# A change to a kernel

A Trainium2 kernel in raw Bass. Each change is traced through the code before it is run; then its result is given, and at the end why.

## The inputs

From the reference program:

~~~python
D_MODEL = 1024
BATCH = 1
SEQ = 1024
DEPTH = 1
DEC_BATCH = 8
DEC_SEQ = 4
PAST_LEN = 8192
PAGE_SIZE = 128
D_A = D_MODEL // 2
H_A = 4
DK = D_A // H_A
DV = D_A // H_A
D_B = D_MODEL - D_A
POOL_WINDOWS = (2, 4, 8, 16)
POOL_GROUP = D_B // len(POOL_WINDOWS)
POOL_HIST = max(POOL_WINDOWS) - 1
D_MIX = D_A + D_B
D_IN = 4 * D_A + D_B
CHUNK = 64
N_EXPERTS = 32
TOP_K = 4
D_FF = 1024
SWIGLU_LIMIT = 7.0
SWIGLU_ALPHA = 1.702
EPS = 1e-6
kernel_name = "hymba_hgrn2_pool_moe_adaln_step"
_drawn_inputs = setup_inputs
def setup_inputs(seed: int = 0) -> dict:
    key = jax.random.key(seed)
    ks = jax.random.split(key, 24)
    f32 = jnp.float32
    nrm = lambda k, shp, s: jax.random.normal(k, shp, f32) * s
    return {
        "x_prompt": nrm(ks[0], (BATCH, SEQ, D_MODEL), 1.0),
        "x_sample": nrm(ks[1], (DEC_BATCH, DEC_SEQ, D_MODEL), 1.0),
        "state_hgrn": nrm(ks[2], (DEPTH, DEC_BATCH, H_A, DK, DV), 0.5),
        "state_pool": nrm(ks[3], (DEPTH, DEC_BATCH, POOL_HIST, D_B), 1.0),
        "c_prompt": nrm(ks[4], (BATCH, D_MODEL), 1.0),
        "c_sample": nrm(ks[5], (DEC_BATCH, D_MODEL), 1.0),
        "w_ada": nrm(ks[6], (DEPTH, D_MODEL, 6 * D_MODEL), 0.5 * D_MODEL ** -0.5),
        "b_ada": nrm(ks[7], (DEPTH, 6 * D_MODEL), 0.02),
        "norm1": 1.0 + nrm(ks[8], (DEPTH, D_MODEL), 0.02),
        "norm2": 1.0 + nrm(ks[9], (DEPTH, D_MODEL), 0.02),
        "w_in": nrm(ks[10], (DEPTH, D_MODEL, D_IN), D_MODEL ** -0.5),
        "lower_bounds": nrm(ks[11], (DEPTH + 1, D_A), 0.5),
        "hgrn_norm": 1.0 + nrm(ks[12], (DEPTH, H_A, DV), 0.02),
        "w_pool": nrm(ks[13], (DEPTH, len(POOL_WINDOWS), POOL_GROUP, POOL_GROUP), POOL_GROUP ** -0.5),
        "pool_scale": 1.0 + nrm(ks[14], (DEPTH, D_B), 0.1),
        "w_out": nrm(ks[15], (DEPTH, D_MIX, D_MODEL), D_MIX ** -0.5),
        "w_router": nrm(ks[16], (DEPTH, D_MODEL, N_EXPERTS), D_MODEL ** -0.5),
        "b_router": nrm(ks[17], (DEPTH, N_EXPERTS), 0.01),
        "w_gu": nrm(ks[18], (DEPTH, N_EXPERTS, D_MODEL, 2 * D_FF), D_MODEL ** -0.5),
        "b_gu": nrm(ks[19], (DEPTH, N_EXPERTS, 2 * D_FF), 0.02),
        "w_down": nrm(ks[20], (DEPTH, N_EXPERTS, D_FF, D_MODEL), D_FF ** -0.5),
        "b_down": nrm(ks[21], (DEPTH, N_EXPERTS, D_MODEL), 0.02),
        "final_norm": 1.0 + nrm(ks[22], (D_MODEL,), 0.02),
    }
def setup_inputs(seed=0):
    import zlib
    import numpy as np
    out = dict(_drawn_inputs(seed))
    spreads = {}
    factors = {'norm1': 3.156,
     'norm2': 3.0,
     'hgrn_norm': 5.531,
     'b_router': 20.056,
     'b_gu': 8.0,
     'b_down': 42.403,
     'final_norm': 7.897}
    for name, (base, spread) in spreads.items():
        noise = np.random.default_rng([zlib.crc32(name.encode()), seed]).standard_normal(out[name].shape)
        drawn = base * np.exp(spread * noise) if base else spread * noise
        out[name] = __import__('jax').numpy.asarray(drawn.astype(out[name].dtype))
    for name, factor in factors.items():
        out[name] = (out[name] * factor).astype(out[name].dtype)
    return out
~~~

## The kernel

This version passes the check below. Parts that the changes do not touch are left out, as marked.

~~~python
from contextlib import ExitStack
import concourse.bass as bass
from concourse import mybir
F32 = mybir.dt.float32
F32R = mybir.dt.float32r
BF16 = mybir.dt.bfloat16
I32 = mybir.dt.int32
U32 = mybir.dt.uint32
ALU = mybir.AluOpType
ACT = mybir.ActivationFunctionType
AX = mybir.AxisListType.X
P = 128
# ... lines 13 to 29 left out
FF = 1024
FT = FF // P
# ... lines 32 to 65 left out
def mixing(nc, a, scratch, out, keep):
    s = Signals(nc, "mix")
    with ExitStack() as ctx:
# ... lines 69 to 143 left out
        S = sb("S", [P, HW])
# ... lines 145 to 398 left out
        def _(pe):
# ... lines 400 to 542 left out
            def project_out_sample(t):
                pe.wait_ge(s["oT"], t + 1)
                pe.wait_ge(s["pool_y"], t + 1)
                W = D // H
# ... lines 547 to 736 left out
        def _(act):
# ... lines 738 to 750 left out
            def norm_in_sample():
                act.wait_ge(s["rows_n"], 16 * (2 + NB))
                quarter = slice(NS, 2 * NS)
# ... lines 754 to 756 left out
            def split_weights(panel, units=range(KT // 2)):
# ... lines 758 to 760 left out
                for u in units:
                    act.activation(fq[:, panel, 0, 2 * u:2 * u + 2, :], raw[:, 2 * u:2 * u + 2, :], ACT.Copy).then_inc(s["fq_hi"], 1)
# ... lines 763 to 765 left out
            def high_part(n, T):
# ... lines 767 to 772 left out
                for half, bank in enumerate(turn_ps(n)):
                    act.wait_ge(s["hT_ps"], 2 * n + half + 1)
                    act.activation(dst[:, half * 4:half * 4 + 4, 0, at:at + T], bank[:, 0:4 * T].rearrange("p (k t) -> p k t", k=4), ACT.Copy).then_inc(s["h_hi"], 1)
            def high_raw(n, T):
                if n:
                    act.wait_ge(s["hT_out"], 16 * n)
                for half, bank in enumerate(turn_ps(n)):
                    act.wait_ge(s["h_lo"], 2 * n + half + 1)
                    act.activation(hTf[:, half * 4 * T:(half + 1) * 4 * T], bank[:, 0:4 * T], ACT.Copy).then_inc(s["h_raw"], 1)
# ... lines 782 to 806 left out
            def keep_v(t):
                act.wait_ge(s["v_mm"], t + 1)
                act.wait_ge(s["carried"], t + 1)
                act.activation(vx[:, :, HIST:HIST + P], X3[:, :].rearrange("p (h t) -> p h t", h=H), ACT.Copy).then_inc(s["vx"], 1)
            def keep_row():
                act.wait_ge(s["sam_mm"], 1)
                act.activation(sample["row0"], X2[:, 0:P], ACT.Copy).then_inc(s["row_s"], 1)
            def keep_v_sample(t):
                act.wait_ge(s["v_mm"], t + 1)
                act.activation(vxs[:, :, :, HIST:HIST + TS], X2[:, 0:H * NS].rearrange("p (h b t) -> p h b t", h=H, b=NB), ACT.Copy)
                act.activation(vtc, X2[:, 0:H * NS], ACT.Copy).then_inc(s["vtc"], 1)
            def keep_hist():
                act.wait_ge(s["hist_ps"], 1)
                act.activation(vxs[:, :, :, 0:HIST], X3[:, 0:H * NB * HIST].rearrange("p (h b t) -> p h b t", h=H, b=NB), ACT.Copy).then_inc(s["vx"], 1)
            def keep_i_sample():
                act.wait_ge(s["sam_mm"], 2)
                for m in range(H):
                    last = act.activation(sample["v"][0:NS, m * P:(m + 1) * P], X3[m * NS:(m + 1) * NS, 0:P], ACT.Copy)
# ... lines 825 to 830 left out
            def keep_i(t):
                act.wait_ge(s["i_mm"], t + 1)
                act.activation(v[:, :], X2[:, :], ACT.Copy).then_inc(s["v"], 1)
# ... lines 834 to 836 left out
            def k_rows(t, T, bank):
                act.wait_ge(s["kT_ps"], t + 1)
                act.activation(of(T)["kT"][0:T, :], bank[0:T, :], ACT.Copy).then_inc(s["kT"], 1)
# ... lines 840 to 847 left out
            def o_cols(t, T):
                act.wait_ge(s["oT_ps"], t + 1)
                act.activation(of(T)["mixT"][:, 0:H * T], T0[:, 0:H * T], ACT.Copy).then_inc(s["oT"], 1)
# ... lines 851 to 859 left out
            def h2_low(t, T):
                act.wait_ge(s["h2T_ps"], 2 * t + 1)
                act.activation(h2T[:, 0:4 * T], T0[:, 0:4 * T], ACT.Copy).then_inc(s["h2T_lo"], 1)
# ... lines 863 to 903 left out
            for p in range(2, EARLY):
                store_mod(p)
                act.wait_ge(s["spread"], p + 1)
                act.activation(add1[:, (p - 2) * 512:(p - 1) * 512], ada_ps[p][:, :], ACT.Copy).then_inc(s["add1"], 1)
# ... lines 908 to 968 left out
            act.activation(row_p[:, :], X2[:, :], ACT.Copy).then_inc(s["vrow"], 1)
            act.wait_ge(s["vrow_ps"], 2)
            act.activation(row_s, X0[0:NS, :], ACT.Copy).then_inc(s["vrow"], 1)
# ... lines 972 to 983 left out
        def _(dve):
# ... lines 985 to 999 left out
            def norm_in(n, T):
                col = 6 + n % 2
                invert(rs, T, col, 1, "1", n + 1)
                for half in range(2):
                    cut = slice(half * 512, (half + 1) * 512)
                    row = xs[n % 2][:, cut]
                    dve.scalar_tensor_tensor(out=row, in0=row, scalar=rs[:, col:col + 1], in1=mul1[:, cut], op0=ALU.mult, op1=ALU.mult).then_inc(s["h0"], 1)
                    dve.wait_ge(s["h0"], 2 * n + half + 1)
                    dve.tensor_tensor(row, row, add1[:, cut], ALU.add).then_inc(s["h1"], 1)
# ... lines 1009 to 1011 left out
            def norm_in_sample():
# ... lines 1013 to 1018 left out
                for half in range(2):
                    cut = slice(half * 512, (half + 1) * 512)
                    dve.scalar_tensor_tensor(out=xs_in[:, cut], in0=xs_in[:, cut], scalar=r, in1=mul_in[:, cut], op0=ALU.mult, op1=ALU.mult).then_inc(s["h0"], 1)
                    dve.wait_ge(s["h0"], 2 * TILES + half + 1)
                    dve.tensor_tensor(xs_in[:, cut], xs_in[:, cut], add_in[:, cut], ALU.add).then_inc(s["h1"], 1)
            def split_weights(panel, units=range(KT // 2)):
                raw = (w_v, w_i)[panel]
                for u in units:
                    dve.wait_ge(s["fq_hi"], panel * 4 + u + 1)
                    cut = slice(2 * u, 2 * u + 2)
                    dve.tensor_tensor(fq[:, panel, 1, cut, :], raw[:, cut, :], fq[:, panel, 0, cut, :].bitcast(F32), ALU.subtract).then_inc(s["fq_lo"], 1)
            def low(n, T):
                dst, at = part_of(n, T)
                for half, bank in enumerate(turn_ps(n)):
                    dve.wait_ge(s["h_hi"], 2 * n + half + 1)
                    cut = slice(half * 4, half * 4 + 4)
                    dve.tensor_tensor(dst[:, cut, 1, at:at + T], bank[:, 0:4 * T].rearrange("p (k t) -> p k t", k=4),
                                      dst[:, cut, 0, at:at + T].bitcast(F32), ALU.subtract).then_inc(s["h_lo"], 1)
# ... lines 1037 to 1109 left out
            def residual(t, j):
# ... lines 1111 to 1114 left out
                cut = slice(j * 512, (j + 1) * 512)
                dve.tensor_tensor(h2[:, cut], (X0, X1)[j][:, :], gate1[:, cut], ALU.mult).then_inc(s["half"], 1)
                dve.wait_ge(s["half"], 4 * t + j + 1)
                last = dve.tensor_tensor(xr[:, cut], xr[:, cut], h2[:, cut], ALU.add)
# ... lines 1119 to 1125 left out
            def residual_sample():
                W = D // H
                dve.wait_ge(s["out_mm"], 2 * TILES + 2)
                for g in range(H):
                    cut = slice(g % 2 * W, g % 2 * W + W)
                    dve.tensor_tensor(h2_s[:, g // 2, cut], L0[g * NS:(g + 1) * NS, 0:W], gate1_s[:, g // 2, cut], ALU.mult).then_inc(s["half"], 1)
# ... lines 1132 to 1149 left out
            def norm_out(t, T):
                invert(rs, T, 1, 1, "2", t + 1)
                for half in range(2):
                    cut = slice(half * 512, (half + 1) * 512)
                    dve.scalar_tensor_tensor(out=h2[0:T, cut], in0=xr[0:T, cut], scalar=rs[0:T, 1:2], in1=mul2[0:T, cut], op0=ALU.mult, op1=ALU.mult).then_inc(s["half"], 1)
                    dve.wait_ge(s["half"], 4 * t + half + 3)
                    dve.tensor_tensor(h2[0:T, cut], h2[0:T, cut], add2[0:T, cut], ALU.add).then_inc(s["h2"], 1)
# ... lines 1157 to 1263 left out
            for half in range(2):
                cut = slice(half * 512, (half + 1) * 512)
                dve.wait_ge(s["spread"], half + 1)
                dve.scalar_tensor_tensor(out=mul1[:, cut], in0=ada_ps[half][:, :], scalar=1.0, in1=n1[:, cut], op0=ALU.add, op1=ALU.mult).then_inc(s["mul1"], 1)
# ... lines 1268 to 1643 left out
def experts(nc, a, scratch, out, keep):
# ... lines 1645 to 1650 left out
    with ExitStack() as ctx:
# ... lines 1652 to 1677 left out
        gate, up = pair[:, 0:512], pair[:, 512:1024]
        act1 = sb("actm", [P, FF])
        aT = sb("aT", [P, FT, 2, P], F32R)
        y = act1
        act_t = act1[:, 512:1024]
        pg = [[ps(f"pg{u}{b}") for b in range(2)] for u in range(2)]
        py = [ps("py0"), ps("py1")]
        pt = [ps("pt0"), ps("pt1")]
# ... lines 1686 to 1704 left out
        z = [py, pg[0], pg[1], pt]
# ... lines 1706 to 1738 left out
        def part(T, u):
            return slice(None) if T == TAILS[0] else u
# ... lines 1741 to 1816 left out
                sp.wait_ge(s[f"out{j}"], 16 * (ALL // 3))
        @block.gpsimd
        def _(pool):
            def load_slots(item):
                first = field(pool, item, 2, SLOTS - ITEM - TAIL)
                pool.dma_start(idx[:, :], scratch["slots"][bass.ds(first, P), :]).then_inc(s["idx"], 16)
                for T, rows in zip(TAILS, (idx_t, idx_u)):
                    for g in range(P // T):
                        pool.dma_start(rows[g * T:(g + 1) * T, :], scratch["slots"][bass.ds(first + P, T), :]).then_inc(s["idx"], 16)
            def gather(item):
                pool.wait_ge(s["idx"], item * 112)
                pool.sem_inc(s["met"], 1)
                pool.indirect_dma_start(xg[:, :], None, scratch["h2"][:, :],
                                        bass.IndirectOffsetOnAxis(ap=idx[:, 0:1], axis=0)).then_inc(s["xg"], 16)
            def gather_tail():
                pool.indirect_dma_start(xg_t[:, :], None, scratch["h2"][:, :],
                                        bass.IndirectOffsetOnAxis(ap=idx_u[0:TAIL, 0:1], axis=0)).then_inc(s["xg_t"], 16)
            def rotate(item):
                pool.wait_ge(s["xg"], item * 16 + 16)
                pool.wait_ge(s["xg_t"], item * 16 + 16)
                pool.sem_inc(s["met"], 1)
                pool.tensor_copy(nxt[:, :], idx[:, :])
                pool.tensor_copy(nxt_t[:, :], idx_t[:, :])
                pool.tensor_copy(nxt_u[:, :], idx_u[:, :]).then_inc(s["nxt"], 1)
                pool.wait_ge(s["nxt"], item + 1)
                load_slots(item + 1)
            pool.indirect_dma_start(xg[:, :], None, scratch["h2"][:, :],
                                    bass.IndirectOffsetOnAxis(ap=idx[:, 0:1], axis=0)).then_inc(s["xg"], 16)
            gather_tail()
            for g in range(P // TAILS[0]):
                pool.dma_start(idx_t[g * TAILS[0]:(g + 1) * TAILS[0], :], scratch["slots"][P:P + TAILS[0], :]).then_inc(s["first_idx_t"], 16)
            pool.dma_start(now[:, :], scratch["slots"][0:P, :]).then_inc(s["y_out"], 32)
            pool.wait_ge(s["table"], 16)
            pool.wait_ge(s["first_idx_t"], 16 * (P // TAILS[0]))
            rotate(0)
            def head(i):
                pool.wait_ge(s["x_ps"], i * 2 + 2)
                gather(i + 1)
                pool.wait_ge(s["y_out"], i * 32 + 32)
                pool.sem_inc(s["met"], 1)
                pool.tensor_copy(now[:, :], nxt[:, :])
                pool.tensor_copy(now_t[:, :], nxt_t[:, :])
                pool.tensor_copy(now_u[:, :], nxt_u[:, :]).then_inc(s["now"], 1)
                pool.wait_ge(s["now"], i + 1)
                pool.wait_ge(s["xt_ps"], i + 1)
                pool.sem_inc(s["met"], 1)
                gather_tail()
                rotate(i + 1)
            def scatter(i, tail, done, ends):
                if tail:
                    pool.wait_ge(s["y_t"], i + 2)
                    pool.sem_inc(s["met"], 1)
                    pool.indirect_dma_start(scratch["acc"][:, :], bass.IndirectOffsetOnAxis(ap=now_u[0:tail, 1:2], axis=0),
                                            pair[0:tail, :], None, compute_op=ALU.add).then_inc(s[done], 16)
                pool.wait_ge(s["y0"], i + 2)
                pool.wait_ge(s["y1"], i + 2)
                pool.sem_inc(s["met"], 1)
                pool.indirect_dma_start(scratch["acc"][:, :], bass.IndirectOffsetOnAxis(ap=now[:, 1:2], axis=0),
                                        y[:, :], None, compute_op=ALU.add).then_inc(s[done], 16 if tail else 32)
                if ends:
                    pool.wait_ge(s["idx"], i * 112 + 224)
                    pool.sem_inc(s["met"], 1)
            def item(i, tail):
                with pool.If(field(pool, i + 1, 0, IDLE) < IDLE):
                    scatter(i, tail, "y_out", False)
                with pool.Else():
                    scatter(i, tail, "last", True)
            per_class(pool, item, head)
            pool.wait_ge(s["rows"], 32)
            for t, T in tiles[:TILES]:
                pool.wait_ge(s[f"acc{t}"], 16)
                pool.tensor_tensor(acc[t][0:T, :], acc[t][0:T, :], gate2[0:T, :], ALU.mult).then_inc(s["gated"], 1)
        @block.tensor
        def _(pe):
            def transpose_rows(item, half, bank=pt[1]):
                if half == 0:
                    pe.wait_ge(s["xg"], item * 16 + 16)
                elif bank is pt[1]:
                    pe.wait_ge(s["xlo"], item * 2 + 1)
                for c in range(4):
# ... lines 1897 to 1904 stand in the diff
                q = GU + kt
                pe.matmul(py[n][:, :], aT[:, kt, 0, :], hi[q % RING][:, n, :], start=(kt == 0), stop=False)
                pe.matmul(py[n][:, :], aT[:, kt, 0, :], lo[q % RING][:, n, :], start=False, stop=False)
            def down_lo(kt, n):
                return pe.matmul(py[n][:, :], aT[:, kt, 1, :], hi[(GU + kt) % RING][:, n, :], start=False, stop=(kt == KT - 1))
            def tail_rows(i, T):
                pe.wait_ge(s["xg_t"], i * 16 + 16)
                pe.sem_inc(s["met"], 1)
                for kt in range(KT):
                    last = pe.transpose(pt[0][:, kt * T:(kt + 1) * T], xg_t[0:T, kt * P:(kt + 1) * P], identm[0:T, 0:T])
                last.then_inc(s["xt_ps"], 1)
            def tail_bias(T):
                W = per_group(T)
                for u in range(W // 256):
                    for g in range(P // T):
                        pe.matmul(py[u][g * T:(g + 1) * T, :], sel[:, 0:T],
                                  bgu[:, :].rearrange("e (u n) -> e u n", u=2)[:, part(T, u), g * W:(g + 1) * W], start=True, stop=False)
            def tail_up(kt, T):
                W = per_group(T)
                for u in range(W // 256):
                    for g in range(P // T):
                        last = pe.matmul(py[u][g * T:(g + 1) * T, :], xs_t[:, kt * T:(kt + 1) * T], raw[kt][:, part(T, u), g * W:(g + 1) * W],
                                         start=False, stop=(kt == KT - 1))
                return last
            def tail_act(i, T):
                pe.wait_ge(s["act_t"], i + 1)
                for c in range(per_group(T) // P):
                    last = pe.transpose(pg[0][0][:, c * P:(c + 1) * P], act_t[:, c * P:(c + 1) * P], identm[:, :])
                last.then_inc(s["aTt_ps"], 1)
            def tail_down(kt, T):
                W = per_group(T)
                g, c = kt // (W // P), kt % (W // P)
                for n in range(P // T):
                    last = pe.matmul(pg[1][0][n * T:(n + 1) * T, 0:W], aT_t(T)[:, c, g * T:(g + 1) * T],
                                     raw[KT + kt // 2][:, kt % 2, n * W:(n + 1) * W], start=(kt == 0), stop=(kt == KT - 1))
                return last
            def down_tail(i, first, T):
                for c in range(2):
                    pe.wait_ge(s[f"raw{KT + first // 2 + c}"], i * 16 + 16)
                for k in range(4):
                    last = tail_down(first + k, T)
                return last
            HEAD, FOOT = 4, 4
            def bias(i, b):
                if b == 0:
                    pe.wait_ge(s["sel"], i + 1)
                    pe.wait_ge(s["xlo"], i * 2 + 2)
                    pe.wait_ge(s["y_t"], i + 1)
                pe.wait_ge(s["up"], i * 2 + 1 + b)
                for u in range(2):
                    pe.matmul(pg[u][b][:, :], sel[:, :], bgu[:, u * FF + b * 512:u * FF + (b + 1) * 512], start=True, stop=False)
            def up_grain(i, q):
                kt, b = ORDER[q]
                pe.wait_ge(s["lo"], i * GRAINS + q + 1)
                wh, wl = hi[q % RING], lo[q % RING]
                for u in range(2):
                    pe.matmul(pg[u][b][:, :], xs[:, kt, 0, :], wh[:, u, :], start=False, stop=False)
                    pe.matmul(pg[u][b][:, :], xs[:, kt, 0, :], wl[:, u, :], start=False, stop=False)
                for u in range(2):
                    last = pe.matmul(pg[u][b][:, :], xs[:, kt, 1, :], wh[:, u, :], start=False, stop=(kt == KT - 1))
                last.then_inc(s["used"], 1)
            def down_grain(i, kt):
                pe.wait_ge(s["lo"], i * GRAINS + GU + kt + 1)
                for n in range(2):
                    down_hi(kt, n)
                if kt % 4 == 0:
                    pe.wait_ge(s["alo"], i * 2 + kt // 4 + 1)
                for n in range(2):
                    last = down_lo(kt, n)
                last.then_inc(s["used"], 1)
            def head(i):
                for q in range(HEAD):
                    if q < 2:
                        bias(i, q)
                    up_grain(i, q)
            def item(i, tail):
                if tail:
                    tail_rows(i, tail)
                else:
                    for name in ("xt_ps", "gt_mm", "aTt_ps", "yt_mm"):
                        pe.sem_inc(s[name], 1)
                for q in range(HEAD, GU):
                    if tail and q in TAILED:
                        pe.wait_ge(s["lo"], i * GRAINS + q + 1)
                    if tail and q == min(TAILED):
                        pe.wait_ge(s["xt"], i + 1)
                        pe.wait_ge(s["y0"], i + 1)
                        pe.wait_ge(s["y1"], i + 1)
                        pe.sem_inc(s["met"], 1)
                        tail_bias(tail)
                    if tail:
                        for k in TAILED.get(q, ()):
                            last = tail_up(k, tail)
                        if q == GU - 5:
                            last.then_inc(s["gt_mm"], 1)
                    up_grain(i, q)
                transpose_act(i, 0)
                if tail:
                    tail_act(i, tail)
                transpose_rows(i + 1, 0)
                pe.wait_ge(s["aT"], i * 2 + 1)
                pe.wait_ge(s["y0"], i + 1)
                pe.wait_ge(s["y1"], i + 1)
                for kt in range(FOOT):
                    if kt == 2:
                        transpose_act(i, 1)
                    if kt == 3:
                        transpose_rows(i + 1, 1)
                    if tail and kt == 0:
                        pe.wait_ge(s["aT_t"], i + 1)
                        down_tail(i, 0, tail)
                    down_grain(i, kt)
                pe.wait_ge(s["aT"], i * 2 + 2)
                if tail:
                    down_tail(i, FOOT, tail).then_inc(s["yt_mm"], 1)
            def foot(i):
                for kt in range(FOOT, KT - 2):
                    down_grain(i, kt)
                pe.wait_ge(s["lo"], i * GRAINS + GRAINS)
                for n in range(2):
                    for kt in (KT - 2, KT - 1):
                        down_hi(kt, n)
                        last = down_lo(kt, n)
                        if n and kt == KT - 2:
                            last.then_inc(s["used"], 1)
                    last.then_inc(s[f"y_mm{n}"], 1)
            def run_in(count):
                for k in range(count):
                    pe.matmul(pg[k % 2][1][:, 0:P], identm[:, :], identm[:, :], start=True, stop=True)
            run_in(15)
            for half in range(2):
                transpose_rows(0, half, pt[1 - half])
            run_in(10)
            pe.wait_ge(s["b_in"], 16)
            pe.wait_ge(s["table"], 16)
            per_class(pe, item, head, foot)
            for t, T in tiles:
                for g in range(1 if t == TILES else 3):
                    last = pe.matmul(ppT[t // 4][g * E:(g + 1) * E, t % 4 * P:t % 4 * P + T], pdense[0:T, t, :], identm[0:T, 0:T], start=True, stop=True)
                if t % 4 == 3 or t == TILES:
                    last.then_inc(s["pT_ps"], 1)
            def residual_rows(t, T):
                pe.wait_ge(s[f"x1{t}"], 16)
                if t == 0:
                    pe.wait_ge(s["act_end"], 1)
                if t == 1:
                    pe.wait_ge(s["pT"], 3)
                    pe.wait_ge(s["pT_lo"], 2)
                if t == 3:
                    pe.wait_ge(s["dve_end"], 1)
                if t >= 4:
                    pe.wait_ge(s["sum"], t - 3)
                for c in range(2):
                    pe.matmul(z[t % 4][c][0:T, :], identm[0:T, 0:T], x1[t][0:T, c * 512:(c + 1) * 512], start=True, stop=False)
            def bias_rows(t, T):
                if t == 0:
                    pe.wait_ge(s["bd_hi"], 1)
                    pe.wait_ge(s["bd_lo"], 1)
                if t % 4 == 0 and t < TILES:
                    pe.wait_ge(s["pT_lo"], t // 4 + 1)
                for c in range(2):
                    if t < TILES:
                        left, right = pT[t // 4][:, t % 4 * P:(t % 4 + 1) * P], bd[0:STACK, c, :]
                    else:
                        left, right = pT[2][:, :], bdown[0:E, c * 512:(c + 1) * 512]
                    last = pe.matmul(z[t % 4][c][0:T, :], left, right, start=(t == TILES), stop=True)
                last.then_inc(s["bias"], 1)
            residual_rows(*tiles[0])
            for t in range(1, TILES):
                residual_rows(*tiles[t])
                bias_rows(*tiles[t - 1])
            bias_rows(*tiles[TILES - 1])
            pe.wait_ge(s["sum"], TILES - 3)
            bias_rows(*tiles[TILES])
        @block.scalar
        def _(act):
            def split_hi(i, q):
                act.wait_ge(s[f"raw{chunk(q % GRAINS)}"], (i + q // GRAINS) * 16 + 16)
                if q >= RING:
                    wait_used(act, i, q - RING)
                act.activation(hi[q % RING][:, :, :], grain(q % GRAINS), ACT.Copy).then_inc(s["hi"], 1)
            def rows_hi(item, half, bank=pt[1]):
                act.wait_ge(s["x_ps"], item * 2 + half + 1)
                act.activation(xs[:, half * 4:half * 4 + 4, 0, :], bank[:, :].rearrange("p (k t) -> p k t", k=4), ACT.Copy).then_inc(s["xhi"], 1)
            def squash(i, b):
                act.wait_ge(s["gate"], i * 2 + b + 1)
                act.activation(sig[:, :], gate[:, :], ACT.Sigmoid, scale=ALPHA).then_inc(s["sig"], 1)
            def act_cols(i, b):
                act.wait_ge(s["aT_ps"], i * 2 + b + 1)
                act.activation(aT[:, b * 4:b * 4 + 4, 0, :], pt[0][:, :].rearrange("p (k t) -> p k t", k=4), ACT.Copy).then_inc(s["aT"], 1)
            def item(i, tail):
                act.activation(spark[:, 1:2], spark[:, 0:1], ACT.Sigmoid)
                if tail:
                    act.wait_ge(s["xt_ps"], i + 1)
                    act.activation(xs_t[:, 0:KT * tail], pt[0][:, 0:KT * tail], ACT.Copy).then_inc(s["xt"], 1)
                for q in range(RING, GU + 3):
                    split_hi(i, q)
                if not tail:
                    for name in ("xt", "sig_t", "aT_t", "y_t"):
                        act.sem_inc(s[name], 1)
                if tail:
                    act.wait_ge(s["gate_t"], i + 1)
                    act.activation(sig[:, 0:per_group(tail)], gate[:, 0:per_group(tail)], ACT.Sigmoid, scale=ALPHA).then_inc(s["sig_t"], 1)
                squash(i, 0)
                for q in range(GU + 3, GU + 5):
                    split_hi(i, q)
                act_cols(i, 0)
                if tail:
                    act.wait_ge(s["aTt_ps"], i + 1)
                    act.activation(aT_t(tail), pg[0][0][:, 0:per_group(tail)].rearrange("p (c t) -> p c t", t=P), ACT.Copy).then_inc(s["aT_t"], 1)
                squash(i, 1)
                rows_hi(i + 1, 0)
                split_hi(i, GU + 5)
                split_hi(i, GU + 6)
                act_cols(i, 1)
                rows_hi(i + 1, 1)
                split_hi(i, GU + 7)
                if tail:
                    act.wait_ge(s["yt_mm"], i + 1)
                    T, W = tail, per_group(tail)
                    for n in range(P // T):
                        last = act.activation(pair[0:T, n * W:(n + 1) * W], pg[1][0][n * T:(n + 1) * T, 0:W], ACT.Copy)
                    last.then_inc(s["y_t"], 1)
                for q in range(RING - 2):
                    split_hi(i, GRAINS + q)
                act.wait_ge(s["y_mm0"], i + 1)
                act.wait_ge(s["y_out"], i * 32 + 32)
                act.activation(y[:, 0:512], py[0][:, :], ACT.Copy).then_inc(s["y0"], 1)
                act.wait_ge(s["y_mm1"], i + 1)
                act.activation(y[:, 512:1024], py[1][:, :], ACT.Copy).then_inc(s["y1"], 1)
                for q in range(RING - 2, RING):
                    split_hi(i, GRAINS + q)
            act.wait_ge(s["spark"], 1)
            act.sem_inc(s["y0"], 1)
            act.sem_inc(s["y_t"], 1)
            for q in range(5):
                split_hi(0, q)
            for half in range(2):
                rows_hi(0, half, pt[1 - half])
            for q in range(5, RING):
                split_hi(0, q)
            act.wait_ge(s["table"], 16)
            per_class(act, item)
            act.activation(spark[:, 1:2], spark[:, 0:1], ACT.Sqrt).then_inc(s["act_end"], 1)
            act.wait_ge(s["dve_end"], 1)
            for j in range(3):
                act.wait_ge(s["pT_ps"], j + 1)
                n, rows = (4 * P, STACK) if j < 2 else (NS, E)
                act.activation(pT[j][:, 0:n], ppT[j][0:rows, 0:n], ACT.Copy).then_inc(s["pT"], 1)
            act.wait_ge(s["bdown_g"], 1)
            act.activation(bd[0:STACK, :, :], bdown_g[0:STACK, :].rearrange("p (c n) -> p c n", c=2), ACT.Copy).then_inc(s["bd_hi"], 1)
            act.wait_ge(s["epsc"], 1)
            for t, T in tiles:
                act.wait_ge(s["sum"], t + 1)
                act.activation(sq[0:T, :], acc[t][0:T, :], ACT.Square, accum_out=ss[0:T, t:t + 1]).then_inc(s["ss"], 1)
                act.wait_ge(s["ss"], t + 1)
                act.activation(r[0:T, t:t + 1], ss[0:T, t:t + 1], ACT.Sqrt, scale=1.0 / D, bias=eps[0:T, :]).then_inc(s["root"], 1)
        @block.vector
        def _(dve):
            def split_lo(i, q):
                dve.wait_ge(s["hi"], i * GRAINS + q + 1)
                dve.tensor_tensor(lo[q % RING][:, :, :], grain(q % GRAINS), hi[q % RING][:, :, :].bitcast(F32), ALU.subtract).then_inc(s["lo"], 1)
            def rows_lo(item, half, bank=pt[1]):
                dve.wait_ge(s["xhi"], item * 2 + half + 1)
                dve.tensor_tensor(xs[:, half * 4:half * 4 + 4, 1, :], bank[:, :].rearrange("p (k t) -> p k t", k=4),
                                  xs[:, half * 4:half * 4 + 4, 0, :].bitcast(F32), ALU.subtract).then_inc(s["xlo"], 1)
# ... lines 2171 to 2177 stand in the diff
                dve.tensor_scalar(gate[:, :], pg[0][b][:, :], LIMIT, None, ALU.min).then_inc(s["gate"], 1)
                dve.tensor_scalar(up[:, :], pg[1][b][:, :], -LIMIT, LIMIT, ALU.max, ALU.min).then_inc(s["up"], 1)
                dve.wait_ge(s["sig"], i * 2 + b + 1)
                dve.wait_ge(s["now"], i + 1)
                dve.scalar_tensor_tensor(out=gate[:, :], in0=gate[:, :], scalar=now[:, 2:3].bitcast(F32), in1=sig[:, :],
                                         op0=ALU.mult, op1=ALU.mult).then_inc(s["glu"], 1)
                dve.wait_ge(s["glu"], i * 2 + b + 1)
# ... lines 2185 to 2192 stand in the diff
                up_ps = py[0][:, W:2 * W] if T == TAILS[0] else py[1][:, :]
                weight = (now_t if T == TAILS[0] else now_u)[:, 2:3].bitcast(F32)
                dve.wait_ge(s["gt_mm"], i + 1)
                dve.wait_ge(s["y_out"], i * 32 + 32)
                dve.tensor_scalar(gate[:, 0:W], gate_ps, LIMIT, None, ALU.min).then_inc(s["gate_t"], 1)
                dve.tensor_scalar(up[:, 0:W], up_ps, -LIMIT, LIMIT, ALU.max, ALU.min).then_inc(s["up_t"], 1)
                dve.wait_ge(s["sig_t"], i + 1)
                dve.wait_ge(s["now"], i + 1)
                dve.scalar_tensor_tensor(out=gate[:, 0:W], in0=gate[:, 0:W], scalar=weight, in1=sig[:, 0:W],
                                         op0=ALU.mult, op1=ALU.mult).then_inc(s["glu_t"], 1)
                dve.wait_ge(s["glu_t"], i + 1)
                dve.wait_ge(s["up_t"], i + 1)
                dve.scalar_tensor_tensor(out=act_t[:, 0:W], in0=up[:, 0:W], scalar=1.0, in1=gate[:, 0:W],
                                         op0=ALU.add, op1=ALU.mult).then_inc(s["act_t"], 1)
            def act_lo(i, b):
                dve.wait_ge(s["aT"], i * 2 + b + 1)
                dve.tensor_tensor(aT[:, b * 4:b * 4 + 4, 1, :], pt[0][:, :].rearrange("p (k t) -> p k t", k=4),
                                  aT[:, b * 4:b * 4 + 4, 0, :].bitcast(F32), ALU.subtract).then_inc(s["alo"], 1)
            def select(item, e=None):
                if e is None:
                    e = field(dve, item, 1, E - 1)
                dve.tensor_copy(sel[:, :].unsqueeze(1), eye[:, bass.ds(e, 1)].unsqueeze(2).broadcast_to([P, 1, P])).then_inc(s["sel"], 1)
            def head(i):
                for q in range(RING, GU + 3):
                    split_lo(i, q)
            def item(i, tail):
                if tail:
                    swiglu_tail(i, tail)
                else:
                    for name in ("gate_t", "up_t", "glu_t", "act_t"):
                        dve.sem_inc(s[name], 1)
            def foot(i):
                swiglu(i, 0)
                for q in range(GU + 3, GU + 5):
                    split_lo(i, q)
                act_lo(i, 0)
                swiglu(i, 1)
                rows_lo(i + 1, 0)
                split_lo(i, GU + 5)
                split_lo(i, GU + 6)
                act_lo(i, 1)
                rows_lo(i + 1, 1)
                select(i + 1)
                split_lo(i, GU + 7)
                for q in range(RING):
                    split_lo(i, GRAINS + q)
            dve.memset(spark[:, 0:1], 0.0).then_inc(s["spark"], 1)
            dve.sem_inc(s["y1"], 1)
            dve.sem_inc(s["up"], 2)
            for j in range(PARTS):
                dve.tensor_copy(eye[j * E:(j + 1) * E, :], identm[j * E:(j + 1) * E, j * E:(j + 1) * E])
            dve.memset(eye[PARTS * E:P, :], 0.0)
            dve.memset(bgu[PARTS * E:P, :], 0.0)
            dve.engine_nop().then_inc(s["eye"], 1)
            for q in range(5):
                split_lo(0, q)
            dve.wait_ge(s["eye"], 1)
            select(0, 0)
            for half in range(2):
                rows_lo(0, half, pt[1 - half])
            for q in range(5, RING):
                split_lo(0, q)
            dve.wait_ge(s["table"], 16)
            per_class(dve, item, head, foot)
            dve.engine_nop().then_inc(s["dve_end"], 1)
            dve.memset(eps[:, :], EPS).then_inc(s["epsc"], 1)
            dve.wait_ge(s["rows"], 32)
            dve.wait_ge(s["bdown"], 48)
            dve.wait_ge(s["act_end"], 1)
            dve.wait_ge(s["dve_end"], 1)
            dve.tensor_tensor(bdown_g[0:STACK, :], bdown[0:STACK, :], gate2[0:STACK, :], ALU.mult).then_inc(s["bdown_g"], 1)
            for j in range(2):
                dve.wait_ge(s["pT"], j + 1)
                third = pT[j][2 * E:STACK, :]
                dve.tensor_tensor(third, ppT[j][2 * E:STACK, :], third.bitcast(F32), ALU.subtract).then_inc(s["pT_lo"], 1)
            dve.wait_ge(s["bd_hi"], 1)
            second = bd[E:2 * E, :, :]
            dve.tensor_tensor(second, bdown_g[E:2 * E, :].rearrange("p (c n) -> p c n", c=2), second.bitcast(F32), ALU.subtract).then_inc(s["bd_lo"], 1)
            def gated(t, T):
                dve.wait_ge(s["bias"], t + 1)
                dve.wait_ge(s["gated"], t + 1)
                for c in range(2):
                    cut = slice(c * 512, (c + 1) * 512)
                    last = dve.tensor_tensor(acc[t][0:T, cut], acc[t][0:T, cut], z[t % 4][c][0:T, :], ALU.add)
                last.then_inc(s["sum"], 1)
            def gated_sample(t, T):
                dve.wait_ge(s[f"acc{t}"], 16)
                dve.wait_ge(s["bias"], t + 1)
                for c in range(2):
                    cut = slice(c * 512, (c + 1) * 512)
                    last = dve.tensor_tensor(acc[t][0:T, cut], acc[t][0:T, cut], z[t % 4][c][0:T, :], ALU.add)
                last.then_inc(s["biased"], 1)
                dve.wait_ge(s["rows_s"], 16 * NB)
                dve.wait_ge(s["biased"], 1)
                dve.tensor_tensor(acc[t][0:T, :], acc[t][0:T, :], gate2_s[0:T, :], ALU.mult).then_inc(s["gated_s"], 1)
                dve.wait_ge(s[f"x1{t}"], 16)
                dve.wait_ge(s["gated_s"], 1)
                dve.tensor_tensor(acc[t][0:T, :], acc[t][0:T, :], x1[t][0:T, :], ALU.add).then_inc(s["sum"], 1)
            def normed(t, T):
# ... lines 2292 to 2356 left out
~~~

## The check

Each version is built for the chip and then run in the instruction-level simulator with its race detector on. The run must end, and the outputs must be finite and agree with the reference within bounds. A version can fail by a data race, a semaphore race, a deadlock, NaN or inf, wrong values, a read of memory that it has not written, or a refusal by the build. The simulator fills memory that was never written with NaN and refuses most reads of bytes that still belong to an earlier tile.

## Change 1, to the kernel above

~~~diff
--- before.py
+++ after.py
@@ -1897,8 +1897,9 @@
                     last = pe.transpose(bank[:, c * P:(c + 1) * P], xg[:, (half * 4 + c) * P:(half * 4 + c + 1) * P], identm[:, :])
                 last.then_inc(s["x_ps"], 1)
             def transpose_act(i, b):
-                pe.wait_ge(s["act"], i * 2 + b + 1)
                 for c in range(4):
+                    if c % 2 == 0:
+                        pe.wait_ge(s["act"], i * 4 + b * 2 + c // 2 + 1)
                     last = pe.transpose(pt[0][:, c * P:(c + 1) * P], act1[:, (b * 4 + c) * P:(b * 4 + c + 1) * P], identm[:, :])
                 last.then_inc(s["aT_ps"], 1)
             def down_hi(kt, n):
@@ -2171,7 +2172,7 @@
             def swiglu(i, b):
                 wait_used(dve, i, (GU - 4 if b == 0 else GU) - 1)
                 if b:
-                    dve.wait_ge(s["act"], i * 2 + 1)
+                    dve.wait_ge(s["act"], i * 4 + 2)
                 else:
                     dve.wait_ge(s["act_t"], i + 1)
                     dve.wait_ge(s["y_out"], i * 32 + 32)
@@ -2185,8 +2186,10 @@
                 dve.wait_ge(s["up"], i * 2 + b + 3)
                 if b:
                     dve.wait_ge(s["aTt_ps"], i + 1)
-                dve.scalar_tensor_tensor(out=act1[:, b * 512:(b + 1) * 512], in0=up[:, :], scalar=1.0, in1=gate[:, :],
-                                         op0=ALU.add, op1=ALU.mult).then_inc(s["act"], 1)
+                for half in range(2):
+                    cut = slice(half * 256, (half + 1) * 256)
+                    dve.scalar_tensor_tensor(out=act1[:, b * 512 + half * 256:b * 512 + (half + 1) * 256], in0=up[:, cut], scalar=1.0, in1=gate[:, cut],
+                                             op0=ALU.add, op1=ALU.mult).then_inc(s["act"], 1)
             def swiglu_tail(i, T):
                 W = per_group(T)
                 gate_ps = py[0][:, 0:W]
~~~

### Trace

1. The diff, hunk by hunk.
 - `transpose_act`: one wait on `act` before four transposes becomes two, at c=0 and c=2, with threshold `i * 4 + b * 2 + c // 2 + 1`. It touches SBUF `act1`, PSUM `pt[0]` and `aT_ps`.
 - `swiglu`, b=1 entry: the threshold goes from `i * 2 + 1` to `i * 4 + 2`.
 - `swiglu`, end: one 512-column product becomes two of 256, each incrementing `act`. It touches `up`, `gate` and `act1`.

2. Counts on `act`. Each `swiglu` call now adds 2 and each item has two calls, so 4 per item. Item 0: b=0 brings 1, 2; b=1 brings 3, 4. PE waits 1, 2 for b=0 and 3, 4 for b=1. Item 5: increments 21 to 24; PE waits 21, 22, 23, 24. For a last item n the final wait is 4n+4, the total produced. All printed increments of `act` come from DVE in order, so no other increment can meet a wait early. Tail and no-tail items both run `foot`, so the count does not depend on the class.

3. Do the column ranges match the thresholds? For b=0, half 0 writes `act1` 0:256, which c=0,1 read; half 1 writes 256:512, read by c=2,3. For b=1, 512:768 and 768:1024 meet c=0,1 and c=2,3 through `(b * 4 + c) * P`. Inputs are `up[:, cut]` and `gate[:, cut]` with cuts 0:256 and 256:512. The ranges agree exactly.

4. PE may now read `act1` 0:256 while DVE writes 256:512. The bytes are disjoint, and both tensors are SBUF. DVE's product does not touch `pt[0]`, so the earlier transposes cause no bank collision with it.

5. Can the earlier transposes overwrite `pt[0]` before its previous readers finish? For b=1, the readers are `act_cols(i, 0)` and `act_lo(i, 0)`. PE passes `pe.wait_ge(s["aT"], i * 2 + 1)` before reaching `transpose_act(i, 1)`, which covers ACT. For DVE, `act_lo(i, 0)` precedes `swiglu(i, 1)`, and PE's first new wait, 4i+3, needs that call's first product. The Trainium skill states that VectorE's queue is strict FIFO, and a further chain exists: the product comes after waits on `sig` and `glu` of the same call. The new first product lies after `act_lo` just as the old one did.

6. For b=0 the earlier readers are item i-1's `act_cols(i-1, 1)` and `act_lo(i-1, 1)`. PE waited `aT` at 2i in item i-1, and `down_grain` at kt=4 waited `alo` at `(i-1) * 2 + 2`. In a tail item, `tail_rows` rewrites `pt[0]`, ACT reads it, and PE waits `xt` at i+1 before `tail_bias`. The bank is free before the first half arrives.

7. Rewriting `gate` and `up`. In b=1, `dve.wait_ge(s["act"], i * 4 + 2)` waits for both b=0 products, so neither can still read when `gate` is overwritten. For item i+1, b=0, `wait_used` refers to that item's grains, which PE issues after `transpose_act(i, 1)` with its wait at 4i+4. In a tail item, `gt_mm` comes later still on PE. Both paths close.

8. Aliases: `y = act1`, and `act_t` is `act1[:, 512:1024]`. At b=0 the new writes land in 0:512, behind the `y_out` wait. At b=1 both halves stand after `pe`'s tail transposes through `aTt_ps` at i+1. The second product of each pair is inside the same guards.

9. Inputs of the two products: the `glu` and `up` waits stand before the loop, so both halves read finished data. The halves have no dependence on each other. Both inputs are SBUF with the same start partition, so the skill's rule on two SBUF inputs in different quadrants does not apply. Float32 offsets of 256 elements are aligned.

10. Deadlock? After `transpose_act`'s first pair, PE waits only for DVE's next instruction, which has no wait of its own. DVE's later waits match the old order. No cycle forms.

11. Transposes are separate writes of 128 columns in one bank; the pause between pairs accumulates nothing. `aT_ps` still rises once, after c=3, so ACT reads a finished bank.

12. Lines of the sync engine and helpers are left out; the printed waits on `act` were all rescaled. The riskiest new access is the second product's read of `gate` against b=1's overwrite, closed by `i * 4 + 2`. The forecast is that this version passes.

Verdict before the run: it passes the check (chance of passing: 94 in 100).

### Result

The version passed the check.

## Why change 1 passed

A near version failed with a data race:

~~~text
PsumBankConflict: PSUM bank conflict (core 0): Activation READ(pt0) and the earlier PE WRITE(pt0) both use PSUM bank 6, partitions 0-31, and nothing orders them: the earlier instruction is PE instruction #2751 and engine Activation is only synchronized with PE instructions through #2749.
Prior Instruction I-6146 :  PE Matmult out=[dt.float32@pt0_set+384:[[512, 128], [1, 128]]] in=[dt.float32@ident_set:[[128, 128], [1, 128]], dt.float32@actm_set+384:[[1024, 128], [1, 128]]] start_tensor_calc=True stop_tensor_calc=True is_transpose=True tile_size=(128, 128) tile_position=(0, 0)  update:S[moe_aT_ps]++1
[cut]
~~~

From that version to this one (the hunks that bear on the fault; 3 others are left out):

~~~diff
--- before.py
+++ after.py
@@ -1902,6 +1902,5 @@
                         pe.wait_ge(s["act"], i * 4 + b * 2 + c // 2 + 1)
                     last = pe.transpose(pt[0][:, c * P:(c + 1) * P], act1[:, (b * 4 + c) * P:(b * 4 + c + 1) * P], identm[:, :])
-                    if c % 2:
-                        last.then_inc(s["aT_ps"], 1)
+                last.then_inc(s["aT_ps"], 1)
             def down_hi(kt, n):
                 q = GU + kt
@@ -2018,5 +2016,5 @@
                         down_tail(i, 0, tail)
                     down_grain(i, kt)
-                pe.wait_ge(s["aT"], i * 4 + 4)
+                pe.wait_ge(s["aT"], i * 2 + 2)
                 if tail:
                     down_tail(i, FOOT, tail).then_inc(s["yt_mm"], 1)
~~~

The easiest place to break is PSUM bank `pt[0]`. Splitting the `act` wait leaves a gap between the transposes c=0,1 and c=2,3, all writing that one bank. No other engine may read it in the gap unless PE waits for that read before c=2. In this version `last.then_inc(s["aT_ps"], 1)` stands after the loop, so `act_cols` passes `act.wait_ge(s["aT_ps"], i * 2 + b + 1)` only after c=3, then reads the full bank.

The near version raised `aT_ps` after each pair. Its `act_cols` is in a hunk left out; PE's wait on `aT` at `i * 4 + 4` suggests that it copied 256 columns after each rise. The message fits: the earlier write is at `pt0_set+384`, the c=3 transpose with input `actm_set+384` (so b=0), PE #2751, while Activation is synchronized with PE only through #2749, likely c=1 of the same bank. The Activation read is likely the first half copy; its line is cut. Disjoint columns do not help: the message's rule, and the Trainium skill's PSUM page, go by bank and partitions.

The split product itself stays right because the waits were rescaled: two increments per call, four per item, with `i * 4 + 2` before the second call overwrites `gate`. `pt[0]` is reused for b=1 only after PE waits `aT` at `i * 2 + 1` and `alo` at `i * 2 + 1`, in `down_grain` at kt=0.

On a chip. No chip run of this version is shown, and a pass in the simulator leaves that open.

The trace in hindsight. Step 11 decided it: `aT_ps` rises once, after c=3, so ACT reads a finished bank; the near run shows the alternative failing. Step 12 called the `gate` overwrite the riskiest access, while the near version broke on the bank of step 11. One clause of step 7 is loose: in a tail item `gt_mm` comes later on PE than `transpose_act(i, 1)`, but not later than the grain that `wait_used` names, since it rises at `q == GU - 5` just before `up_grain(i, q)`. The path closes all the same. Recounted: 21 to 24 for item 5, 4n+4 at the end, 2i for `aT` in step 6. Step 5 left the strongest line out: PE itself waits `alo` at `i * 2 + 1` in `down_grain` at kt=0, before `transpose_act(i, 1)`, so queue order was not needed. Step 7 rests partly on `wait_used`, whose body is left out. The pass settles, for the simulator only, the count and reuse doubts.

To carry over. When a producer's wait is split so that PE writes one PSUM bank in two bursts, check that the semaphore releasing the bank's reader still rises only after the last burst, or that PE waits for that read before the next burst, since disjoint columns of the bank do not separate the engines.
